# A change to a kernel

A Trainium2 kernel in raw Bass. Each change is traced through the code before it is run; then its result is given, and at the end why.

## The inputs

From the reference program:

~~~python
D_MODEL = 2048
BATCH = 1
SEQ = 256
DEPTH = 1
MIX_WIDTH = D_MODEL
ATT_WIDTH = MIX_WIDTH // 2
HGRN_WIDTH = MIX_WIDTH - ATT_WIDTH
HEAD_DIM = 128
N_ATT_HEADS = ATT_WIDTH // HEAD_DIM
N_KV_GROUPS = 2
HEADS_PER_GROUP = N_ATT_HEADS // N_KV_GROUPS
KV_WIDTH = N_KV_GROUPS * HEAD_DIM
CMP_BLOCK = 32
CMP_STRIDE = 16
SEL_BLOCK = 64
N_SEL = 16
WINDOW = 512
Q_BLOCK = 64
FORCE_BONUS = 1.0e4
ROPE_THETA = 10000.0
HGRN_HEAD_DIM = 128
N_HGRN_HEADS = HGRN_WIDTH // HGRN_HEAD_DIM
HGRN_CHUNK = 64
N_EXPERT_GROUPS = 4
EXPERTS_PER_GROUP = 8
N_EXPERTS = N_EXPERT_GROUPS * EXPERTS_PER_GROUP
EXPERT_TOP_K = 2
D_EXPERT = 512
IN_COLS = ATT_WIDTH + 6 * KV_WIDTH + 3 * N_ATT_HEADS + 4 * HGRN_WIDTH
EPS = 1e-6
kernel_name = 'hybrid_nsa_hgrn2_hmoe_block'
_drawn_inputs = setup_inputs
def setup_inputs(seed: int = 0) -> dict:
    key = jax.random.key(seed)
    ks = jax.random.split(key, 32)
    f32 = jnp.float32
    def nrm(k, shape, scale):
        return jax.random.normal(k, shape, f32) * scale
    L, D = DEPTH, D_MODEL
    offset = jax.random.randint(ks[2], (BATCH, 1), 0, 1024, dtype=jnp.int32)
    return {
        'x': nrm(ks[0], (BATCH, SEQ, D), 1.0),
        'c': nrm(ks[1], (BATCH, D), 1.0),
        'positions': offset + jnp.arange(SEQ, dtype=jnp.int32)[None, :],
        'w_ada': nrm(ks[3], (L, D, 6 * D), 0.5 * D ** -0.5),
        'b_ada': nrm(ks[4], (L, 6 * D), 0.02),
        'g_pre_mix': 1.0 + nrm(ks[5], (L, D), 0.05),
        'g_post_mix': 1.0 + nrm(ks[6], (L, D), 0.05),
        'g_pre_ffn': 1.0 + nrm(ks[7], (L, D), 0.05),
        'g_post_ffn': 1.0 + nrm(ks[8], (L, D), 0.05),
        'w_in': nrm(ks[9], (L, D, IN_COLS), D ** -0.5),
        'w_out': nrm(ks[10], (L, MIX_WIDTH, D), MIX_WIDTH ** -0.5),
        'cmp_pe_k': nrm(ks[11], (L, CMP_BLOCK, HEAD_DIM), 0.02),
        'cmp_w1_k': nrm(ks[12], (L, CMP_BLOCK * HEAD_DIM, HEAD_DIM), (CMP_BLOCK * HEAD_DIM) ** -0.5),
        'cmp_w2_k': nrm(ks[13], (L, HEAD_DIM, HEAD_DIM), HEAD_DIM ** -0.5),
        'cmp_pe_v': nrm(ks[14], (L, CMP_BLOCK, HEAD_DIM), 0.02),
        'cmp_w1_v': nrm(ks[15], (L, CMP_BLOCK * HEAD_DIM, HEAD_DIM), (CMP_BLOCK * HEAD_DIM) ** -0.5),
        'cmp_w2_v': nrm(ks[16], (L, HEAD_DIM, HEAD_DIM), HEAD_DIM ** -0.5),
        'hgrn_lb_logits': nrm(ks[17], (L + 1, HGRN_WIDTH), 0.5),
        'hgrn_g_norm': 1.0 + nrm(ks[18], (L, HGRN_WIDTH), 0.05),
        'w_group': nrm(ks[19], (L, D, N_EXPERT_GROUPS), D ** -0.5),
        'b_group': nrm(ks[20], (L, N_EXPERT_GROUPS), 0.01),
        'w_router': nrm(ks[21], (L, D, N_EXPERTS), D ** -0.5),
        'b_router': nrm(ks[22], (L, N_EXPERTS), 0.01),
        'w_gate': nrm(ks[23], (L, N_EXPERT_GROUPS, EXPERTS_PER_GROUP, D, D_EXPERT), D ** -0.5),
        'w_up': nrm(ks[24], (L, N_EXPERT_GROUPS, EXPERTS_PER_GROUP, D, D_EXPERT), D ** -0.5),
        'w_down': nrm(ks[25], (L, N_EXPERT_GROUPS, EXPERTS_PER_GROUP, D_EXPERT, D), D_EXPERT ** -0.5),
    }
def setup_inputs(seed=0):
    import zlib
    import numpy as np
    out = dict(_drawn_inputs(seed))
    spreads = {}
    factors = {'g_post_ffn': 3.885,
     'cmp_pe_k': 64.0,
     'cmp_pe_v': 8.0,
     'b_group': 3.158,
     'b_router': 6.414}
    for name, (base, spread) in spreads.items():
        noise = np.random.default_rng([zlib.crc32(name.encode()), seed]).standard_normal(out[name].shape)
        drawn = base * np.exp(spread * noise) if base else spread * noise
        out[name] = jnp.asarray(drawn.astype(out[name].dtype))
    for name, factor in factors.items():
        out[name] = (out[name] * factor).astype(out[name].dtype)
    return out
~~~

## The kernel

This version passes the check below. Parts that the changes do not touch are left out, as marked.

~~~python
from contextlib import ExitStack
import numpy as np
import concourse.bass as bass
from concourse import mybir
ALU = mybir.AluOpType
ACT = mybir.ActivationFunctionType
AX = mybir.AxisListType.X
F32 = mybir.dt.float32
I32 = mybir.dt.int32
U32 = mybir.dt.uint32
P = 128
D = 2048
S = 256
TT = S // P
# ... lines 15 to 17 left out
KVG = 2
BLK = 512
NC_CMP = 15
CMP_LEN, CMP_STRIDE = 32, 16
NGRP, EPG = 4, 8
NE = NGRP * EPG
FE = 512
CAP = 64
EPS = 1e-6
# ... lines 27 to 35 left out
TQ, TKC, TVC, THQ, THF, TKS, TKW = 0, 8, 10, 12, 20, 28, 30
# ... lines 37 to 62 left out
    for tt in range(TT):
        tok = tt * P + r[:, None]
        c = np.arange(16)[None, :]
        seen = (c < NC_CMP) & (c * CMP_STRIDE + CMP_LEN - 1 <= tok)
        t[:, C_CNEG + 16 * tt:C_CNEG + 16 * tt + 16] = np.where(seen, 0.0, NEG)
        t[:, C_C01 + 16 * tt:C_C01 + 16 * tt + 16] = seen
    t[:, C_IOTA:C_IOTA + 64] = np.arange(64)[None, :]
    t[:, C_SUM:C_SUM + 160] = (r % 32)[:, None] == (np.arange(160) % 32)[None, :]
    t[:, C_TWO:C_TWO + 36] = r[:, None] % 64 == np.arange(36)[None, :]
    inv = (np.float32(10000.0) ** (-np.arange(0, HD, 2, dtype=np.float32) / np.float32(HD))).astype(np.float32)
    t[:, C_INVF] = np.concatenate([inv, inv])
    return t
STAGES = {
    "tensor_stages": ["vectors_T", "gates_mm", "gates_T", "rec", "cmp_out", "cmp_scores", "pcT", "gains_T", "logits_mm",
                      "logits_T", "ranks", "over_sum"],
    "scalar_stages": ["silc_ready", "x_sd", "lb_exp", "trig", "h_ready_act", "gates_sig", "forget_sig", "q_and_g_silu",
                      "forget_log", "rec_squares", "rec_sd", "cmp_silu", "pc_exp", "y_sd", "x2_sd",
# ... lines 80 to 87 stand in the diff
class Signal:
    def __init__(self, sem):
        self.sem = sem
        self.n = 0
class Lane:
    def __init__(self, eng, own):
        self.eng = eng
        self.own = own
        self.last = None
    def do(self, ins, sig=None):
        sig = sig or self.own
        ins.then_inc(sig.sem, 1)
        sig.n = sig.n + 1
        self.last = (sig, sig.n)
# ... lines 102 to 119 stand in the diff
        def sb(name, shape, dt=F32):
            return ctx.enter_context(nc.sbuf_tensor(name, shape, dt))
        sems = {}
        def sig(name):
            if name in STAGE_OF:
                stages, n = STAGE_OF[name]
                counted = sig(stages)
                assert counted.n == n - 1, name
                return counted
            if name not in sems:
                sems[name] = Signal(ctx.enter_context(nc.semaphore(name)))
            return sems[name]
        def wait(eng, name, n=1):
            if name in STAGE_OF:
                name, n = STAGE_OF[name]
            eng.wait_ge(sig(name).sem, n)
        def inc(ins, name):
            counted = sig(name)
            ins.then_inc(counted.sem, 1)
            counted.n = counted.n + 1
        ring = sb("ring", [P, HB, 8, BLK])
        RX = sb("RX", [P, 4096])
        RH = sb("RH", [P, 4096])
        RT = sb("RT", [P, 32, 256])
        RN = sb("RN", [P, 5120])
# ... lines 145 to 151 left out
        ones = sb("ones", [P, P])
# ... lines 153 to 157 left out
        rti = sb("rti", [P, 16], U32)
        cwo = sb("cwo", [P, TT, NE])
        wk = sb("wk", [P, TT, 2])
        flag = sb("flag", [P, 1], I32)
# ... lines 162 to 168 left out
        rt = silf[:, 0:256]
# ... lines 170 to 198 left out
        hid = RN[:, 2304:2816]
# ... lines 200 to 205 left out
        dhid, dsil, dhidT = hid, sil, RN[:, 0:512]
        GB = [4, 5, 6]
        posi = RG[:, 0, 3 * S:4 * S].bitcast(I32)
        bank = [ctx.enter_context(nc.psum_tensor(f"bank{i}", [P, BLK], F32)) for i in range(8)]
# ... lines 210 to 222 left out
        def _(sp):
            def send(s, src, name=None, value=0):
                if name:
                    wait(sp, name, value)
                dst = half(s)
                if src.shape[1] == CMP_LEN:
                    dst = ring[:, s, :, :].rearrange("p a b -> p (a b)").rearrange("p (a b) -> p a b", a=CMP_LEN)
                sp.dma_start(dst, src).then_inc(sig(f"landed{s}").sem, 16)
# ... lines 231 to 288 left out
            wait(sp, "flag_ready")
            over = nc.sync.value_load(flag[0:1, 0:1], min_val=0, max_val=2 * S)
            wait(sp, "expert_used", NE * HB)
            with sp.If(over > 0):
                with sp.Fori(0, NE) as e:
# ... lines 294 to 298 left out
                    sp.sem_inc(sig("dense_here").sem, 1)
            with sp.Else():
                sp.nop()
            wait(sp, "out0")
            sp.dma_start(out[0:P, :], x_t[:, 0, :]).then_inc(sig("stored").sem, 16)
            wait(sp, "out1")
# ... lines 305 to 307 left out
        def _(pe):
            mm = nc.tensor.matmul
# ... lines 310 to 318 left out
            inc(last, "vectors_T")
# ... lines 320 to 329 left out
            def ada_sum(t, slot, n, b=0):
                pe.wait_ge(sig("part_copied").sem, part_number(n)) if not isinstance(n, int) or n > 0 else None
                for r in range(4):
                    if r % 2 == 0:
                        landed(2 * slot + r // 2, t)
                    for j in range(4):
                        k = 4 * r + j
                        last = mm(bank[b][32 * j:32 * j + 32, :], silc[:, k, :], ring[:, 2 * slot + k // 8, k % 8, :],
# ... lines 338 to 341 left out
            def ada_cols(n, steps=None):
# ... lines 343 to 348 left out
                for j in range(4):
                    last = mm(bank[7][:, j * P:(j + 1) * P], part[:, j * P:(j + 1) * P], ones[:, :], start=True, stop=True)
# ... lines 351 to 363 left out
            for k in range(KT):
                last = mm(bank[5][0:N_GATES, 0:S], wg24[:, k, :], hT[:, k, :], start=k == 0, stop=k == KT - 1)
            inc(last, "gates_mm")
            def fill_feature_tile(s0, t, c, b, n, release, full=None):
                if n is not None:
                    pe.wait_ge(sig(f"taken{b}").sem, n + 1)
                for k in range(KT):
                    if k % 8 == 0:
                        landed(s0 + k // 8, t)
                    last = mm(bank[b][:, 0:S], ring[:, s0 + k // 8, k % 8, c:c + P], hT[:, k, :], start=k == 0, stop=k == KT - 1)
# ... lines 374 to 379 left out
            def fill_token_tile(s0, t, c, w, tt, b, n, release, src, full=None):
                if n is not None:
                    pe.wait_ge(sig(f"taken{b}").sem, n + 1)
                for k in range(KT):
                    if k % 8 == 0:
                        landed(s0 + k // 8, t)
                    last = mm(bank[b][:, 0:w], src(k)[:, tt * P:(tt + 1) * P], ring[:, s0 + k // 8, k % 8, c:c + w],
# ... lines 387 to 410 left out
            inc(last, "gates_T")
# ... lines 412 to 426 left out
            def level(n):
# ... lines 428 to 436 left out
                if s == 128:
                    for h in range(NH):
                        last = mm(bank[3 + h // 4][:, (h % 4) * P:(h % 4 + 1) * P], z[:, h, 0:P], z[:, h, P:S], start=True, stop=True)
                elif s == 64:
                    for tt in range(TT):
                        for h in range(NH):
                            t0 = tt * P
                            last = mm(bank[5 + tt][0:64, h * 64:(h + 1) * 64], z[:, h, t0:t0 + 64], z[:, h, t0 + 64:t0 + P],
                                      start=True, stop=True)
                elif s == 32:
                    for h in range(NH):
                        for tt in range(TT):
                            for q in range(2):
                                t0 = tt * P + q * 64
                                last = mm(bank[3][64 * q:64 * q + 32, (tt * NH + h) * 32:(tt * NH + h + 1) * 32],
                                          z[:, h, t0:t0 + 32], z[:, h, t0 + 32:t0 + 64], start=True, stop=True,
                                          skip_group_check=True)
                else:
                    for h in range(NH):
                        for tt in range(TT):
                            for q in range(4):
# ... lines 458 to 460 left out
                                last = mm(bank[4 + n % 3][32 * q:32 * q + 32, (tt * NH + h) * 32:(tt * NH + h + 1) * 32],
                                          kk, qq, start=True, stop=True, skip_group_check=True)
                last.then_inc(sig("products").sem, 1)
            def rec_out():
                wait(pe, "decay_ready")
                for tt in range(TT):
                    for h in range(NH):
                        o = bank[3 + 2 * tt + h // 4][:, (h % 4) * P:(h % 4 + 1) * P]
                        for jt in range(tt + 1):
                            aT = at[:, h, tt * P:(tt + 1) * P] if jt == 0 else at[:, h, S:S + P]
                            last = mm(o, aT, htok[:, h // 4, jt, (h % 4) * P:(h % 4 + 1) * P], start=jt == 0, stop=jt == tt)
                inc(last, "rec")
# ... lines 473 to 481 left out
            def rope(n):
# ... lines 483 to 488 left out
                last = mm(bank[3 + n % 2][:, :], cst[:, C_ROT:C_ROT + P], RT[:, c0:c0 + 2, :], start=True, stop=True)
# ... lines 490 to 502 left out
            for v in range(2):
# ... lines 504 to 507 left out
                for r in range(8):
                    for j in range(4):
                        q = 4 * r + j
                        last = mm(bank[5 + v][32 * j:32 * j + 32, 0:P], blkv[:, q, :], w1v[:, q, :],
# ... lines 512 to 519 left out
            for v in range(2):
                wait(pe, "cmp_part", v + 1)
                last = mm(bank[5 + v][:, 256:256 + 160], RX[:, 2048 + v * P:2048 + (v + 1) * P], cst[:, C_SUM:C_SUM + 160], start=True, stop=True)
# ... lines 523 to 526 left out
            last = mm(bank[3][:, 0:P], w2[:, 0, :], cmph[:, 0, 0:P], start=True, stop=True)
            for g in range(KVG):
                last = mm(bank[4][:, g * P:(g + 1) * P], cmph[:, 1, 16 * g:16 * g + P], w2[:, 1, :], start=True, stop=True)
            inc(last, "cmp_out")
# ... lines 531 to 536 left out
            for tt in range(TT):
                for h in range(NH):
                    last = mm(bank[2][:, (tt * NH + h) * 16:(tt * NH + h + 1) * 16], RT[:, TQ + h, tt * P:(tt + 1) * P],
                              kcT[:, h // 4, 0:16], start=True, stop=True)
            inc(last, "cmp_scores")
            def scores(h):
                g = h // 4
                for br, tk in enumerate((TKS, TKW)):
# ... lines 545 to 547 left out
                    for tt in range(TT):
                        c0, n = (0, P) if tt == 0 else (P, 2 * P)
                        mm(bank[b][:, c0:c0 + n], RT[:, TQ + h, tt * P:(tt + 1) * P], RT[:, tk + g, 0:n], start=True, stop=False)
                        last = mm(bank[b][:, c0 + n - P:c0 + n], ident, cst[:, C_NEG:C_NEG + P], start=False, stop=True)
# ... lines 552 to 562 left out
            def values(h):
# ... lines 564 to 569 left out
                mm(o[:, 0:S], vc4[32 * (h % 4):32 * (h % 4) + 32, g, :], pcT[32 * (h % 4):32 * (h % 4) + 32, g, :],
                   start=True, stop=False)
                for br in range(2):
                    wait(pe, f"probsT_copied{br}", h + 1)
                    v = vtok[:, br, :, g * P:(g + 1) * P]
                    mm(o[:, 0:S], v[:, 0, :], probsT[:, h % 2, br, 0:S], start=False, stop=False)
                    last = mm(o[:, P:S], v[:, 1, :], probsT[:, h % 2, br, S:S + P], start=False, stop=br == 1)
# ... lines 577 to 583 left out
            inc(last, "pcT")
            wait(pe, "pcT_copied")
# ... lines 586 to 601 left out
            for n in range(4):
                t, pair_ = full_block(OUT0 + n)
                for tt in range(TT):
                    b = 2 * n + tt
                    if b == 2:
                        wait(pe, "gains_ready")
                        inc(tr(bank[7][0:2 * KT, 0:P], gcol, ident), "gains_T")
                    if b == 7:
                        wait(pe, "gains_T_copied")
                    fill_token_tile(2 * pair_, t, 0, BLK, tt, b, None, tt == 1, mixed, "y_half")
            wait(pe, "xn2_ready_act")
            transpose_tokens("xn2_ready", xn2, "x2")
            for half_ in range(2):
                wait(pe, f"x2_copied{half_}", 4)
            wait(pe, "router_in", 32)
            for k in range(KT):
                r0 = 64 * (k % 2)
                last = mm(bank[6][r0:r0 + 36, 0:S], wrt[:, k, :], h2T[:, k, :], start=k < 2, stop=k >= KT - 2,
                          skip_group_check=True)
            inc(last, "logits_mm")
            wait(pe, "logits_biased")
            for tt in range(TT):
                last = mm(bank[7][:, tt * 64:tt * 64 + 36], part[:, tt * P:(tt + 1) * P], cst[:, C_TWO:C_TWO + 36], start=True, stop=True)
            inc(last, "logits_T")
            wait(pe, "chosen")
            mm(bank[7][:, 128:160], cst[:, C_UP:C_UP + P], sel[:, 0, :], start=True, stop=True)
# ... lines 628 to 635 stand in the diff
                    if m >= 3:
                        pe.wait_ge(sig("gathered_used").sem, (n - 1) * 4 + 1)
                    elif not isinstance(n, int):
                        pe.wait_ge(sig("gathered_used").sem, (n - 1) * 4)
                    for k in range(4 * m, 4 * m + 4):
                        for tt in range(TT):
                            last = mm(bank[GB[m % 3]][:, (k % 4) * P:(k % 4 + 1) * P], xn2[:, tt, k * P:(k + 1) * P],
# ... lines 643 to 648 stand in the diff
                pe.wait_ge(sig("rows_copied").sem, n * 4 + 2)
                for i in range(8):
                    if i >= 4:
                        pe.wait_ge(sig("scatter_added").sem, (n - 1) * 8 + (i - 3))
                    tt, c = i // 4, i % 4
                    mm(bank[4 + i % 4][:, :], ohwT[:, tt * P:(tt + 1) * P], rows[:, c * BLK:(c + 1) * BLK],
                       start=True, stop=True).then_inc(sig("scattered").sem, 1)
            def pair(p, gather_next, scatter_last=True):
                for q in range(2):
                    e = p * 2 + q
                    for k in range(KT):
                        if q == 0 and k % 4 == 0:
                            pe.wait_ge(sig("gathered_used").sem, p * 4 + (k // 4 + 1))
                        if k % 8 == 0:
                            for s in range(2):
                                pe.wait_ge(sig(f"expert_landed{2 * (k // 8) + s}").sem, e * 16 + 16)
                        for s in range(2):
                            last = mm(bank[0][64 * s:64 * s + 64, :], tokT[:, k, q * CAP:(q + 1) * CAP],
# ... lines 667 to 681 left out
                    for f in range(4):
                        last = tr(bank[1][:, f * P:(f + 1) * P], hid[:, f * P:(f + 1) * P], ident)
                    last.then_inc(sig("hiddenT").sem, 1)
                    pe.wait_ge(sig("rows_copied").sem, e * 2 + 2)
                    pe.wait_ge(sig("hiddenT_copied").sem, e + 1)
                    for k in range(4):
# ... lines 688 to 690 left out
                        for n in (0, 2, 1, 3):
                            last = mm(bank[2 + n % 2][64 * (n // 2):64 * (n // 2) + 64, :], hidT[:, k * CAP:(k + 1) * CAP],
# ... lines 693 to 700 left out
            wait(pe, "flag_ready")
            over = nc.tensor.value_load(flag[0:1, 0:1], min_val=0, max_val=2 * S)
            with pe.If(over > 0):
                wait(pe, "rows_copied", 2 * NE + 2)
                wait(pe, "gathered_used", 4 * (NE // 2))
                wait(pe, "scatter_added", 8 * (NE // 2))
                pe.sem_inc(sig("dense_used").sem, 1)
                with pe.Fori(0, NE) as e:
                    pe.wait_ge(sig("dense_here").sem, e + 1)
                    for tt in range(TT):
                        c = e * 2 + tt
                        for s in range(2):
                            for k in range(KT):
                                last = mm(bank[s][:, :], h2T[:, k, tt * P:(tt + 1) * P], ring[:, 2 * (k // 8) + s, k % 8, :],
# ... lines 715 to 721 left out
                        for n in range(4):
                            for k in range(4):
                                wdn = ring[:, 4 + k // 2, :, :].rearrange("p (k a) b -> p k (a b)", k=2)[:, k % 2, :]
                                last = mm(bank[4 + n][:, :], dhidT[:, k * P:(k + 1) * P], wdn[:, n * BLK:(n + 1) * BLK],
# ... lines 726 to 728 left out
                    pe.sem_inc(sig("dense_used").sem, 1)
# ... lines 730 to 733 left out
        def _(act):
            lane = Lane(act, sig("act_steps"))
            do, settle = lane.do, lane.settle
# ... lines 737 to 746 left out
            act.sem_inc(sig("small_loads_sent").sem, 1)
# ... lines 748 to 751 left out
            act.dma_start(brt[0:NGRP, :], a["b_group"]).then_inc(sig("brt_in").sem, 16)
            act.dma_start(brt[NGRP:36, :], a["b_router"]).then_inc(sig("brt_in").sem, 16)
# ... lines 754 to 761 left out
            def copy_transposed(tag, dst):
                for m in range(0, 8, 2):
                    wait(act, f"{tag}_T", m + 1)
                    do(fn(dst[:, 2 * m:2 * m + 2, :], bank[1 + m % 4][:, :], ACT.Copy), sig(f"{tag}_copied0"))
            copy_transposed("x1", hT)
            def modulate(dst, which, ready):
                for k in (0, 1, 4, 5, 8, 9, 12, 13):
                    do(fn(dst[:, k, :], dst[:, k, :], ACT.Identity, bias=aff[:, 2 * which + 1, k:k + 1],
# ... lines 770 to 775 left out
            settle()
            modulate(hT, 0, "h_ready_act")
            for b in (1, 3):
                act.sem_inc(sig(f"taken{b}").sem, 1)
            wait(act, "gates_mm")
            do(fn(gsig, bank[5][0:N_GATES, 0:S], ACT.Sigmoid), sig("gates_sig"))
            settle()
            act.sem_inc(sig("taken5").sem, 1)
            def take(b, name, value, dst, src):
                act.wait_ge(sig(name).sem, value)
                fn(dst, src, ACT.Copy).then_inc(sig(f"taken{b}").sem, 1)
# ... lines 787 to 790 left out
            with act.Fori(0, 4) as i:
                for m in range(4):
                    dst = RT[:, bass.ds(i * 4 + THQ + m, 1), :]
                    if m < 3:
                        take(1 + m, f"full{1 + m}", i + 1, dst, bank[1 + m][:, 0:S])
                    else:
                        take(4, "ring_used", i * 4 + (USED["HGRN"] + 2), dst, bank[4][:, 0:S])
# ... lines 798 to 802 left out
            def take_tile(j):
# ... lines 804 to 808 left out
                dst = RT[:, j, :] if blk < 3 else RT[:, {3: TKS, 4: TKW}[blk] + m, :] if m < 2 else vtok[:, blk - 3, m - 2, :]
                do(fn(dst, bank[TILE_BANKS[m]][:, 0:S], ACT.Copy), sig("tile_taken"))
# ... lines 811 to 879 left out
            wait(act, "y_var")
# ... lines 881 to 884 left out
            wait(act, "x2_var")
            do(fn(st[:, 4:6], st[:, 4:6], ACT.Sqrt), sig("x2_sd"))
            wait(act, "x2_rstd")
            do(fn(xn2[:, 1, :], x_t[:, 1, :], ACT.Copy, scale=st[:, 5:6]), sig("xn2_ready_act"))
            wait(act, "aff2_ready")
# ... lines 890 to 894 left out
            wait(act, "group_shift")
            for tt in range(TT):
                do(fn(rt[:, 208 + 4 * tt:212 + 4 * tt], rt[:, 36 * tt:36 * tt + 4], ACT.Exp, bias=rt[:, 216 + tt:217 + tt],
                      accum_out=rt[:, 218 + tt:219 + tt]))
            do(fn(rt[:, 220:222], rt[:, 220:222], ACT.Exp), sig("route_exp"))
            act.sem_inc(sig("rows_copied").sem, 1)
            with act.Fori(0, NE // 2) as p:
                for q in range(2):
# ... lines 903 to 914 left out
                    ins.then_inc(sig("rows_copied").sem, 1)
            wait(act, "flag_ready")
            over = nc.scalar.value_load(flag[0:1, 0:1], min_val=0, max_val=2 * S)
# ... lines 918 to 929 left out
            wait(act, "ysum_var")
            do(fn(st[:, 8:10], st[:, 8:10], ACT.Sqrt), sig("ysum_sd"))
        @block.gpsimd
        def _(pool):
            inc(nc.gpsimd.memset(silc[:, :, :], 0.0), "silc_zero")
            inc(nc.gpsimd.memset(ones[:, :], 1.0), "ones_ready")
# ... lines 936 to 940 left out
            inc(nc.gpsimd.memset(at[:, :, :], 0.0), "at_zero")
            wait(pool, "gains_T_copied")
# ... lines 943 to 948 left out
                src = gain_rows[n * KT:(n + 1) * KT, :].rearrange("(o k) p -> o (k p)", o=1).to_broadcast([P, D])
                pool.dma_start(RG[:, n, :], src).then_inc(sig("gains_in").sem, 16)
            for tt in range(TT):
                pool.dma_start(x_t[:, tt, :], a["x"][tt * P:(tt + 1) * P, :]).then_inc(sig(f"x_again{tt}").sem, 16)
            pool.dma_start(wrt[:, :, 0:NGRP], a["w_group"].rearrange("(k p) c -> p k c", p=P)).then_inc(sig("router_in").sem, 16)
            pool.dma_start(wrt[:, :, NGRP:36], a["w_router"].rearrange("(k p) c -> p k c", p=P)).then_inc(sig("router_in").sem, 16)
            wait(pool, "ring_used", USED["FULL"] + 2 * (OUT0 + 4))
            inc(nc.gpsimd.memset(ysum, 0.0), "ysum_zero")
        @block.vector
        def _(dve):
            lane = Lane(dve, sig("dve_steps"))
            do, settle = lane.do, lane.settle
            v = nc.vector
            ts, tt_op, stt = v.tensor_scalar, v.tensor_tensor, v.scalar_tensor_tensor
# ... lines 963 to 970 stand in the diff
                dve.sem_inc(sig(f"taken{b}").sem, 1)
            def ada_part(n, used_value, b=0):
                dve.wait_ge(sig("ring_used").sem, used_value)
                if not isinstance(n, int) or n > 0:
                    dve.wait_ge(sig("mod_cols").sem, n)
                v.tensor_copy(part[:, :], bank[b][:, :]).then_inc(sig("part_copied").sem, 1)
            def ada_mod(n):
                dve.wait_ge(sig("mod_cols").sem, n + 1)
                v.tensor_copy(mod[:, bass.ds(n * 4, 4)], bank[7][:, :].rearrange("p (j c) -> p j c", j=4)[:, :, 0])\
                    .then_inc(sig("mod_copied").sem, 1)
            def copy_transposed(tag, dst):
                for m in range(1, 8, 2):
                    wait(dve, f"{tag}_T", m + 1)
                    do(v.tensor_copy(dst[:, 2 * m:2 * m + 2, :], bank[1 + m % 4][:, :]), sig(f"{tag}_copied1"))
# ... lines 985 to 987 left out
            step(ts(st[:, 2:4], st[:, 0:2], 1.0 / D, EPS, ALU.mult, ALU.add), "x_var")
            wait(dve, "x_sd")
            step(v.reciprocal(st[:, 6:8], st[:, 4:6]))
            ada_part(1, 4)
            ada_mod(1)
            for tt in range(TT):
                do(ts(x_t[:, tt, :], x_t[:, tt, :], st[:, 6 + tt:7 + tt], None, ALU.mult), sig("xn_ready") if tt else None)
# ... lines 995 to 998 left out
            settle()
            angf, turns, turni = RG[:, 0, 0:S], RG[:, 0, S:2 * S], RG[:, 0, 2 * S:3 * S].bitcast(I32)
            step(v.tensor_copy(angf, posi))
            step(ts(angf, angf, cst[:, C_INVF:C_INVF + 1], None, ALU.mult))
            for dst, quarter, shift in ((sinT, 0.0, 0.0), (cosT, 0.25, float(np.pi / 2))):
                step(ts(turns, angf, float(1.0 / (2 * np.pi)), quarter, ALU.mult, ALU.add))
                step(v.tensor_copy(turni, turns))
                step(v.tensor_copy(turns, turni))
                step(stt(dst[:, :], turns, -TWO_PI_HI, angf, ALU.mult, ALU.add))
                step(stt(dst[:, :], turns, -TWO_PI_MID, dst[:, :], ALU.mult, ALU.add))
                step(stt(dst[:, :], turns, -TWO_PI_LO, dst[:, :], ALU.mult, ALU.add))
                step(ts(dst[:, :], dst[:, :], shift, PI_SAFE, ALU.add, ALU.min))
                step(ts(dst[:, :], dst[:, :], -PI_SAFE, None, ALU.max), "angles" if quarter else None)
            l0, l1 = vec[:, 1, V_LB0:V_LB0 + NH], vec[:, 1, V_LB1:V_LB1 + NH]
            lb, lb1 = lbc[:, 0, :], lbc[:, 1, :]
            step(tt_op(lbc[:, 2, :], l0, l1, ALU.max))
            step(tt_op(lb, l0, lbc[:, 2, :], ALU.subtract))
            step(tt_op(lb1, l1, lbc[:, 2, :], ALU.subtract), "lb_logits")
# ... lines 1017 to 1019 left out
            def affine(which, gpre, c_shift, ready):
                bada = vec[:, 0, V_BADA:V_BADA + 6 * KT]
                scale, shift = aff[:, 2 * which, :], aff[:, 2 * which + 1, :]
                do(tt_op(shift, mod[:, c_shift:c_shift + KT], bada[:, c_shift:c_shift + KT], ALU.add))
                step(tt_op(scale, mod[:, c_shift + KT:c_shift + 2 * KT], bada[:, c_shift + KT:c_shift + 2 * KT], ALU.add))
                step(stt(scale, scale, 1.0, gpre, ALU.add, ALU.mult), ready)
            wait(dve, "mod_copied", ADA_DVE)
            affine(0, vec[:, 0, V_GPRE1:V_GPRE1 + KT], 0, "aff1_ready")
            def modulate(dst, which, ready):
                for k in (2, 3, 6, 7, 10, 11, 14, 15):
                    do(ts(dst[:, k, :], dst[:, k, :], aff[:, 2 * which, k:k + 1], aff[:, 2 * which + 1, k:k + 1],
                          ALU.mult, ALU.add), sig(ready) if k == KT - 1 else None)
            modulate(hT, 0, "h_ready_dve")
            with dve.Fori(0, 4) as i:
                for j in range(2):
                    t = i * 2 + (LAND["HGRN"][0] + j)
                    dve.wait_ge(sig("mod_cols").sem, i * 2 + (ADA_DVE + j))
                    for k in range(KT):
# ... lines 1038 to 1040 left out
                        if k == 0:
                            ins = ts(part[:, :], w, silc[:, k, 0:1], None, ALU.mult)
                        else:
                            dve.wait_ge(sig("ada_steps").sem, i * 32 + (16 * j + k))
                            ins = stt(part[:, :], w, silc[:, k, 0:1], part[:, :], ALU.mult, ALU.add)
# ... lines 1046 to 1049 left out
            step(tt_op(lbc[:, 2, :], lb, lb1, ALU.add))
            step(v.reciprocal(lbc[:, 2, :], lbc[:, 2, :]))
            step(tt_op(lb, lb, lbc[:, 2, :], ALU.mult))
            step(ts(lb1, lb, -1.0, 1.0, ALU.mult, ALU.add))
            wait(dve, "forget_sig")
            fT = RT[:, THF:THF + NH, :]
            for h in range(NH):
                do(ts(fT[:, h, :], fT[:, h, :], lb1[:, h:h + 1], lb[:, h:h + 1], ALU.mult, ALU.add))
            settle()
            step(ts(kT[:, :, :], fT, -1.0, 1.0, ALU.mult, ALU.add), "forget_ready")
            wait(dve, "forget_log")
            wait(dve, "ones_ready")
            for h in range(NH):
                do(v.tensor_tensor_scan(out=fT[:, h, :], data0=ones[:, 0:1].broadcast_to([P, S]), data1=fT[:, h, :],
                                        initial=0.0, op0=ALU.mult, op1=ALU.add))
            settle()
            wait(dve, "q_and_g_silu")
            wait(dve, "g_norm_in", 16)
            for tt in range(TT):
                g_t = htok[:, 2:4, tt, :]
                do(tt_op(g_t, g_t, gnorm.rearrange("p (i c) -> p i c", i=2), ALU.mult))
# ... lines 1071 to 1076 left out
            def spans(n):
# ... lines 1078 to 1083 left out
                do(tt_op(zl, mid, bl, ALU.subtract))
                do(tt_op(zr, br, mid, ALU.subtract), sig("spans"))
            def factors(n):
# ... lines 1087 to 1089 left out
                do(tt_op(zl, zl, halves(kflat, s)[0], ALU.mult))
                do(tt_op(zr, zr, halves(qflat, s)[1], ALU.mult), sig("factors"))
            def products(n):
# ... lines 1093 to 1108 left out
                else:
# ... lines 1110 to 1112 left out
                    dst = (acc if n == 3 else acc_new).rearrange("p (m i) -> p m i", m=16)
                    step(tt_op(dst, src, mask, ALU.mult), "products_used")
                    if n > 3:
                        step(tt_op(acc, acc, acc_new, ALU.add))
# ... lines 1117 to 1132 left out
            step(ts(st[:, 0:16], st[:, 0:16], 1.0 / HD, EPS, ALU.mult, ALU.add), "rec_var")
            wait(dve, "rec_sd")
            step(v.reciprocal(st[:, 0:16], st[:, 0:16]))
            for tt in range(TT):
                for h in range(NH):
                    n = tt * NH + h
                    do(stt(orec[:, tt, h * P:(h + 1) * P], bank[3 + 2 * tt + h // 4][:, (h % 4) * P:(h % 4 + 1) * P],
# ... lines 1140 to 1146 left out
            for n, (c0, j) in enumerate(ROPE_TILES):
# ... lines 1148 to 1150 left out
                step(tt_op(tmp, bank[3 + n % 2][:, :].rearrange("p (a t) -> p a t", a=2), sin2, ALU.mult), "roped_mul")
                step(tt_op(RT[:, c0:c0 + 2, :], RT[:, c0:c0 + 2, :], cos2, ALU.mult))
                step(tt_op(RT[:, c0:c0 + 2, :], RT[:, c0:c0 + 2, :], tmp, ALU.add), "roped")
            wait(dve, "tile_taken", 12)
            for w, (src, pe0) in enumerate(((TKC, V_PEK), (TVC, V_PEV))):
                dst = RX[:, w * 1024:(w + 1) * 1024].rearrange("p (q g c) -> p q g c", q=CMP_LEN, g=KVG)
                step(v.memset(dst[:, :, :, NC_CMP:16], 0.0))
                for g in range(KVG):
                    strided = RT[:, src + g, :].rearrange("p (c q) -> p q c", q=CMP_STRIDE)
                    for hf in range(2):
                        pos = vec[:, 1, pe0 + 16 * hf:pe0 + 16 * hf + 16].rearrange("p (q o) -> p q o", o=1)\
                            .broadcast_to([P, CMP_STRIDE, NC_CMP])
                        do(tt_op(dst[:, 16 * hf:16 * hf + 16, g, 0:NC_CMP], strided[:, :, hf:hf + NC_CMP], pos, ALU.add),
# ... lines 1164 to 1182 left out
            step(tt_op(cs, bank[2][:, 0:256].rearrange("p (t h c) -> p t h c", t=TT, h=NH), per_block(C_CNEG), ALU.add))
            step(v.reduce_max(st[:, 48:64], cs2, AX))
            step(tt_op(cs2, cs2, bcast(48), ALU.subtract), "pc_shifted")
            wait(dve, "pc_exp")
            step(tt_op(cs, cs, per_block(C_C01), ALU.mult))
            step(v.reduce_sum(st[:, 48:64], cs2, AX))
            step(ts(st[:, 48:64], st[:, 48:64], 1e-30, None, ALU.max))
            step(v.reciprocal(st[:, 48:64], st[:, 48:64]))
            step(tt_op(st[:, 48:64].rearrange("p (t h) -> p t h", t=TT), st[:, 48:64].rearrange("p (t h) -> p t h", t=TT),
                       gts[:, :, :].rearrange("p t (h b) -> p t h b", b=3)[:, :, :, 0], ALU.mult))
            step(v.memset(pcp[:, :, :], 0.0))
            step(tt_op(pcp[:, :, :].rearrange("p t (h c) -> p (t h) c", c=32)[:, :, 0:16], cs2, bcast(48), ALU.mult), "pc_ready")
            ada_block(2)
            def maxima(h):
# ... lines 1197 to 1203 left out
                settle()
                step(ts(st[:, s0:s0 + 4], st[:, s0:s0 + 4], SCALE, None, ALU.mult), "maxima")
            maxima(0)
            wait(dve, "pcT")
            do(v.tensor_copy(pcT[:, :, :], bank[1][:, :].rearrange("p (g t) -> p g t", g=KVG)), sig("pcT_copied"))
            for h in range(NH):
# ... lines 1210 to 1214 left out
                step(v.reciprocal(st[:, s0 + 8:s0 + 12], st[:, s0 + 4:s0 + 8]))
                step(tt_op(st[:, s0 + 8:s0 + 12].rearrange("p (b t) -> p b t", b=2), st[:, s0 + 8:s0 + 12].rearrange("p (b t) -> p b t", b=2),
                           gts[:, :, 3 * h + 1:3 * h + 3].rearrange("p t b -> p b t"), ALU.mult))
                for br in range(2):
                    for tt in range(TT):
                        c0, n = (0, P) if tt == 0 else (P, 2 * P)
                        w = probs[:, h % 2, br, c0:c0 + n]
                        do(ts(w, w, st[:, s0 + 8 + 2 * br + tt:s0 + 9 + 2 * br + tt], None, ALU.mult), sig("probs") if tt else None)
# ... lines 1223 to 1229 left out
            affine(1, vec[:, 1, V_GPRE2:V_GPRE2 + KT], 3 * KT, "aff2_ready")
# ... lines 1231 to 1233 left out
            step(tt_op(gain, both, bada, ALU.add))
            step(tt_op(gain, gain, vec[:, 1, V_GPOST1:V_GPOST1 + 2 * KT].rearrange("p (n k) -> p n k", n=2), ALU.mult), "gains_ready")
            wait(dve, "gains_T")
            step(v.tensor_copy(part[0:2 * KT, 0:P], bank[7][0:2 * KT, 0:P]), "gains_T_copied")
            wait(dve, "gains_in", 32)
            for n in range(4):
                for tt in range(TT):
                    wait(dve, "y_squares", 2 * n + tt + 1)
                    if n == 3 and tt == 1:
                        step(v.reduce_sum(st[:, 2:4], st[:, 20:28].rearrange("p (t n) -> p t n", t=TT), AX))
                        step(ts(st[:, 2:4], st[:, 2:4], 1.0 / D, EPS, ALU.mult, ALU.add), "y_var")
                    w = slice(n * BLK, (n + 1) * BLK)
                    do(tt_op(y[:, tt, w], bank[2 * n + tt][:, :], RG[:, 0, w], ALU.mult), sig("y_copied"))
            wait(dve, "y_sd")
            step(v.reciprocal(st[:, 2:4], st[:, 2:4]))
            for tt in range(TT):
                wait(dve, f"x_again{tt}", 16)
                do(stt(x_t[:, tt, :], y[:, tt, :], st[:, 2 + tt:3 + tt], x_t[:, tt, :], ALU.mult, ALU.add), sig("x2_ready"))
            wait(dve, "x2_squares", 2)
            step(ts(st[:, 4:6], st[:, 4:6], 1.0 / D, EPS, ALU.mult, ALU.add), "x2_var")
            wait(dve, "x2_sd")
            step(v.reciprocal(st[:, 4:6], st[:, 4:6]), "x2_rstd")
            do(ts(xn2[:, 0, :], x_t[:, 0, :], st[:, 4:5], None, ALU.mult), sig("xn2_ready"))
            for m in range(1, 8, 2):
                wait(dve, "x2_T", m + 1)
                for k in (2 * m, 2 * m + 1):
                    do(ts(h2T[:, k, :], bank[1 + m % 4][:, (k % 2) * S:(k % 2 + 1) * S], aff[:, 2, k:k + 1], aff[:, 3, k:k + 1],
                          ALU.mult, ALU.add), sig("x2_copied1") if k % 2 else None)
# ... lines 1262 to 1265 left out
            step(ts(part[0:36, 0:S], bank[6][0:36, 0:S], brt[:, 0:1], None, ALU.add), "logits_biased")
            wait(dve, "logits_T")
            step(v.tensor_copy(rt[:, 0:72].rearrange("p (t c) -> p t c", t=TT),
                               bank[7][:, 0:128].rearrange("p (t c) -> p t c", t=TT)[:, :, 0:36]))
            iota = cst[:, C_IOTA:C_IOTA + 64]
            step(v.memset(rt[:, 72:104], -3.0e38))
            top, sl = rt[:, 104:120], rt[:, 120:136]
            num = rt[:, 224:232]
            groups8 = rt[:, 72:88].rearrange("p (t c) -> p t c", t=TT)
            step(v.tensor_copy(groups8[:, :, 0:NGRP], rt[:, 0:72].rearrange("p (t c) -> p t c", t=TT)[:, :, 0:NGRP]))
            for tt in range(TT):
                do(v.max(top[:, 8 * tt:8 * tt + 8], groups8[:, tt, :]))
            settle()
            for tt in range(TT):
                do(v.max_index(rti[:, 8 * tt:8 * tt + 8], top[:, 8 * tt:8 * tt + 8], groups8[:, tt, :]))
            settle()
            two = top.rearrange("p (t c) -> p t c", t=TT)
# ... lines 1283 to 1297 stand in the diff
                step(stt(num[:, 2 + 2 * k:4 + 2 * k], num[:, 0:2], float(EPG), num[:, 2 + 2 * k:4 + 2 * k], ALU.mult, ALU.add))
            oh = onehots
            for tt in range(TT):
                for k in range(2):
# ... lines 1302 to 1313 stand in the diff
                if not first:
                    dve.wait_ge(sig("gathered").sem, (n - 1) * 4)
                for tt in range(TT):
                    for q in range(2):
                        e = (n - 1) * 2 + q
                        ins = ts(onehot[:, tt, q * CAP:(q + 1) * CAP], iota, rank[:, tt, bass.ds(e, 1)], sel[:, tt, bass.ds(e, 1)],
                                 ALU.is_equal, ALU.mult)
# ... lines 1321 to 1326 stand in the diff
            over_rt = rt[:, 0:64].rearrange("p (t e) -> p t e", t=TT)
# ... lines 1328 to 1338 stand in the diff
                for tt in range(TT):
                    for q in range(2):
                        e = (n - 1) * 2 + q
                        ins = ts(ohw[:, tt, q * CAP:(q + 1) * CAP], iota, rank[:, tt, bass.ds(e, 1)], cw[:, tt, bass.ds(e, 1)],
                                 ALU.is_equal, ALU.mult)
                ins.then_inc(sig("ohw").sem, 1)
            def add_scattered(n):
                for i in range(8):
                    dve.wait_ge(sig("scattered").sem, (n - 1) * 8 + (i + 1))
                    w = ysum[:, i // 4, (i % 4) * BLK:(i % 4 + 1) * BLK]
                    tt_op(w, w, bank[4 + i % 4][:, :], ALU.add).then_inc(sig("scatter_added").sem, 1)
            def tokens(n):
                for m in range(4):
                    dve.wait_ge(sig("gathered").sem, (n - 1) * 4 + (m + 1))
                    for k in range(4 * m, 4 * m + 4):
                        ins = ts(tokT[:, k, :], bank[GB[m % 3]][:, (k % 4) * P:(k % 4 + 1) * P], aff[:, 2, k:k + 1], aff[:, 3, k:k + 1],
                                 ALU.mult, ALU.add)
                    ins.then_inc(sig("gathered_used").sem, 1)
            def pair(p, gather_next, scatter_last=True):
                for q in range(2):
                    e = p * 2 + q
                    if q == 0:
                        weighted_onehot(p + 1)
                    if q == 1 and gather_next:
                        onehot_pair(p + 2, False)
                    dve.wait_ge(sig("silu").sem, e + 1)
                    tt_op(hid[0:64, :], bank[0][64:128, :], sil[64:128, :], ALU.mult).then_inc(sig("hidden").sem, 1)
                    if q == 0 and scatter_last:
                        add_scattered(p)
                    if q == 1 and gather_next:
                        tokens(p + 2)
                    dve.wait_ge(sig("expert_used").sem, e * HB + 6)
                    for n in range(2):
# ... lines 1372 to 1377 stand in the diff
                pair(p, True)
            pair(NE // 2 - 1, False)
            add_scattered(NE // 2)
            wait(dve, "scatter_added", 8 * (NE // 2))
            over = nc.vector.value_load(flag[0:1, 0:1], min_val=0, max_val=2 * S)
            with dve.If(over > 0):
                with dve.Fori(0, NE) as e:
                    for tt in range(TT):
                        c = e * 2 + tt
                        dve.wait_ge(sig("dense_silu").sem, c + 1)
                        stt(dhid[:, :], bank[1][:, :], cwo[:, tt, bass.ds(e, 1)], dsil[:, :], ALU.mult, ALU.mult)\
                            .then_inc(sig("dense_hid").sem, 1)
                        dve.wait_ge(sig("dense_T").sem, c + 1)
                        v.tensor_copy(dhidT[:, :], bank[2][:, :]).then_inc(sig("dense_T_copied").sem, 1)
                        dve.wait_ge(sig("dense_down").sem, c + 1)
                        for n in range(4):
                            w = ysum[:, tt, n * BLK:(n + 1) * BLK]
                            ins = tt_op(w, w, bank[4 + n][:, :], ALU.add)
# ... lines 1396 to 1399 left out
            dve.sem_inc(sig("ysum_ready").sem, 1)
            for tt in range(TT):
                do(tt_op(y[:, tt, :], ysum[:, tt, :], RG[:, 1, :], ALU.mult))
            wait(dve, "ysum_squares", 2)
            step(ts(st[:, 8:10], st[:, 8:10], 1.0 / D, EPS, ALU.mult, ALU.add), "ysum_var")
            wait(dve, "ysum_sd")
            step(v.reciprocal(st[:, 8:10], st[:, 8:10]))
            for tt in range(TT):
                do(stt(x_t[:, tt, :], y[:, tt, :], st[:, 8 + tt:9 + tt], x_t[:, tt, :], ALU.mult, ALU.add), sig(f"out{tt}"))
def kernel(**inputs):
    import concourse.bacc as _bacc
    from concourse.bass_utils import run_bass_kernel_spmd as _run
    lay = {k: np.ascontiguousarray(v) for k, v in inputs.items()}
    arrays = {
# ... lines 1414 to 1423 left out
        "b_group": lay["b_group"].reshape(NGRP, 1),
# ... lines 1425 to 1436 left out
    for name, arr in arrays.items():
# ... lines 1438 to 1443 left out
~~~

## The check

Each version is built for the chip and then run in the instruction-level simulator with its race detector on. The run must end, and the outputs must be finite and agree with the reference within bounds. A version can fail by a data race, a semaphore race, a deadlock, NaN or inf, wrong values, a read of memory that it has not written, or a refusal by the build. The simulator fills memory that was never written with NaN and refuses most reads of bytes that still belong to an earlier tile.

## Change 1, to the kernel above

~~~diff
--- before.py
+++ after.py
@@ -80,8 +80,8 @@
                       "xn2_ready_act", "route_exp", "ysum_sd"],
     "vector_stages": ["vec_ready", "x_var", "xn_ready", "angles", "lb_logits", "aff1_ready", "h_ready_dve", "gates_ready",
                       "forget_ready", "decay_ready", "rec_var", "kc_ready", "vc_ready", "pc_shifted", "pc_ready",
-                      "pcT_copied", "aff2_ready", "gains_ready", "gains_T_copied", "y_var", "x2_var", "x2_rstd", "xn2_ready", "logits_biased", "group_shift", "chosen", "over_counted",
-                      "over_read", "ysum_var", "out0", "out1"],
+                      "pcT_copied", "aff2_ready", "gains_ready", "gains_T_copied", "y_var", "x2_var", "x2_rstd", "xn2_ready",
+                      "logits_biased", "group_shift", "chosen", "over_counted", "over_read", "ysum_var", "out0", "out1"],
     "gpsimd_stages": ["silc_zero", "ones_ready", "at_zero", "ysum_zero"],
 }
 STAGE_OF = {name: (sem, n + 1) for sem, names in STAGES.items() for n, name in enumerate(names)}
@@ -102,18 +102,6 @@
     def settle(self):
         sig, n = self.last
         self.eng.wait_ge(sig.sem, n)
-    def begin_loop(self, i, per):
-        self.bases = {s: s.n for s in per}
-        self.per = per
-        self.i = i
-        for s in per:
-            s.n = s.n + i * per[s]
-        self.starts = {s: s.n for s in per}
-        self.last = None
-    def end_loop(self, iters):
-        for s, k in self.per.items():
-            s.n = self.bases[s] + iters * k
-        self.last = (self.own, self.own.n)
 def block_kernel(nc, a, out):
     gain_rows = nc.dram_tensor("gain_rows", [2 * KT, P], F32, kind="Internal").ap()
     with ExitStack() as ctx:
@@ -628,8 +616,6 @@
             mm(bank[7][:, 160:192], ones[:, :], sel[:, 0, :], start=True, stop=False)
             last = mm(bank[7][:, 160:192], cst[:, C_UP:C_UP + P], sel[:, 1, :], start=False, stop=True)
             inc(last, "ranks")
-            wait(pe, "over_counted")
-            inc(mm(bank[7][:, 192:193], ones[:, :], rt[:, 200:201], start=True, stop=True), "over_sum")
             def gather(n):
                 pe.wait_ge(sig("onehot").sem, n)
                 for m in range(4):
@@ -643,6 +629,8 @@
                                       onehot[:, tt, :], start=tt == 0, stop=tt == TT - 1)
                     last.then_inc(sig("gathered").sem, 1)
             gather(1)
+            wait(pe, "over_counted")
+            inc(mm(bank[7][:, 192:193], ones[:, :], rt[:, 200:201], start=True, stop=True), "over_sum")
             wait(pe, "over_read")
             def scatter(n):
                 pe.wait_ge(sig("ohwT_copied").sem, n)
@@ -963,8 +951,6 @@
             def step(ins, name=None):
                 do(ins, sig(name) if name else None)
                 settle()
-            def rstd(dst, squares, n, var, sd):
-                step(ts(dst, squares, 1.0 / n, EPS, ALU.mult, ALU.add), var)
             wait(dve, "vectors_T")
             do(v.tensor_copy(vec[:, :, :], bank[0][:, 0:2 * P]), sig("vec_ready"))
             for b in (2, 4, 6):
@@ -1283,15 +1269,24 @@
             twoi = rti[:, :].rearrange("p (t c) -> p t c", t=TT)
             do(ts(rt[:, 216:218], two[:, :, 0], -1.0, None, ALU.mult))
             step(v.tensor_copy(num[:, 0:2], twoi[:, :, 0]))
-            for tt in range(TT):
-                le = rt[:, 36 * tt + 4:36 * tt + 36]
-                step(ts(rt[:, 240:244], iota[:, 0:NGRP], num[:, tt:tt + 1], None, ALU.is_equal))
-                step(ts(sl[:, 8 * tt:8 * tt + 8], le[:, 0:8], rt[:, 240:241], None, ALU.mult))
-                for g in range(1, NGRP):
-                    step(stt(sl[:, 8 * tt:8 * tt + 8], le[:, 8 * g:8 * g + 8], rt[:, 240 + g:241 + g], sl[:, 8 * tt:8 * tt + 8],
-                             ALU.mult, ALU.add))
-                step(v.max(top[:, 8 * tt:8 * tt + 8], sl[:, 8 * tt:8 * tt + 8]))
-                step(v.max_index(rti[:, 8 * tt:8 * tt + 8], top[:, 8 * tt:8 * tt + 8], sl[:, 8 * tt:8 * tt + 8]))
+            le = [rt[:, 36 * tt + 4:36 * tt + 36] for tt in range(TT)]
+            is_group = [rt[:, 240 + 4 * tt:244 + 4 * tt] for tt in range(TT)]
+            chosen_le = [sl[:, 8 * tt:8 * tt + 8] for tt in range(TT)]
+            for tt in range(TT):
+                do(ts(is_group[tt], iota[:, 0:NGRP], num[:, tt:tt + 1], None, ALU.is_equal))
+            settle()
+            for g in range(NGRP):
+                for tt in range(TT):
+                    x8, here = le[tt][:, 8 * g:8 * g + 8], is_group[tt][:, g:g + 1]
+                    do(ts(chosen_le[tt], x8, here, None, ALU.mult) if g == 0 else
+                       stt(chosen_le[tt], x8, here, chosen_le[tt], ALU.mult, ALU.add))
+                settle()
+            for tt in range(TT):
+                do(v.max(top[:, 8 * tt:8 * tt + 8], chosen_le[tt]))
+            settle()
+            for tt in range(TT):
+                do(v.max_index(rti[:, 8 * tt:8 * tt + 8], top[:, 8 * tt:8 * tt + 8], chosen_le[tt]))
+            settle()
             step(tt_op(rt[:, 220:222], two[:, :, 1], two[:, :, 0], ALU.subtract), "group_shift")
             for k in range(2):
                 step(v.tensor_copy(num[:, 2 + 2 * k:4 + 2 * k], twoi[:, :, k]))
@@ -1302,12 +1297,6 @@
                     do(ts(oh[:, tt, k, :], iota[:, 0:NE], num[:, 2 + 2 * k + tt:3 + 2 * k + tt], None, ALU.is_equal))
             settle()
             step(tt_op(sel[:, :, :], oh[:, :, 0, :], oh[:, :, 1, :], ALU.add), "chosen")
-            wait(dve, "route_exp")
-            step(v.reciprocal(rt[:, 218:220], rt[:, 218:220]))
-            step(ts(rt[:, 222:224], rt[:, 220:222], 1.0, None, ALU.add))
-            step(v.reciprocal(rt[:, 222:224], rt[:, 222:224]))
-            step(tt_op(wk[:, :, 0], rt[:, 218:220], rt[:, 222:224], ALU.mult))
-            step(tt_op(wk[:, :, 1], wk[:, :, 0], rt[:, 220:222], ALU.mult))
             wait(dve, "ranks")
             step(v.tensor_copy(rank[:, :, :], bank[7][:, 128:192].rearrange("p (t e) -> p t e", t=TT)))
             def onehot_pair(n, first):
@@ -1321,6 +1310,12 @@
                         if tt and q:
                             ins.then_inc(sig("onehot").sem, 1)
             onehot_pair(1, True)
+            wait(dve, "route_exp")
+            step(v.reciprocal(rt[:, 218:220], rt[:, 218:220]))
+            step(ts(rt[:, 222:224], rt[:, 220:222], 1.0, None, ALU.add))
+            step(v.reciprocal(rt[:, 222:224], rt[:, 222:224]))
+            step(tt_op(wk[:, :, 0], rt[:, 218:220], rt[:, 222:224], ALU.mult))
+            step(tt_op(wk[:, :, 1], wk[:, :, 0], rt[:, 220:222], ALU.mult))
             for tt in range(TT):
                 step(ts(cw[:, tt, :], oh[:, tt, 0, :], wk[:, tt, 0:1], None, ALU.mult))
                 step(stt(cw[:, tt, :], oh[:, tt, 1, :], wk[:, tt, 1:2], cw[:, tt, :], ALU.mult, ALU.add))
@@ -1328,11 +1323,6 @@
             step(stt(over_rt, rank[:, :, :], float(CAP), sel[:, :, :], ALU.is_ge, ALU.mult))
             step(v.reduce_sum(rt[:, 200:201], rt[:, 0:64], AX), "over_counted")
             step(stt(cwo[:, :, :], rank[:, :, :], float(CAP), cw, ALU.is_ge, ALU.mult))
-            wait(dve, "over_sum")
-            step(v.tensor_copy(flag[:, :], bank[7][:, 192:193]), "over_read")
-            step(v.memset(hid[64:128, :], 0.0))
-            dve.sem_inc(sig("rows_copied").sem, 1)
-            dve.sem_inc(sig("flag_ready").sem, 1)
             def weighted_onehot(n):
                 if not isinstance(n, int) or n > 1:
                     dve.wait_ge(sig("ohwT").sem, n - 1)
@@ -1372,6 +1362,11 @@
                         ins = v.tensor_copy(rows[64 * q:64 * q + 64, n * 1024 + BLK:(n + 1) * 1024], bank[3][64 * n:64 * n + 64, :])
                     ins.then_inc(sig("rows_copied").sem, 1)
             tokens(1)
+            wait(dve, "over_sum")
+            step(v.tensor_copy(flag[:, :], bank[7][:, 192:193]), "over_read")
+            step(v.memset(hid[64:128, :], 0.0))
+            dve.sem_inc(sig("rows_copied").sem, 1)
+            dve.sem_inc(sig("flag_ready").sem, 1)
             wait(dve, "ysum_zero")
             pair(0, True, False)
             with dve.Fori(1, NE // 2 - 1) as p:
~~~

### Trace

1. The diff, hunk by hunk.
 - `STAGES`: the `vector_stages` list is re-wrapped.
 - `Lane`: `begin_loop` and `end_loop` go.
 - PE: `wait(pe, "over_counted")` and the `over_sum` matmul (bank 7, column 192) move from before `gather(1)` to after it.
 - DVE: the helper `rstd` goes.
 - DVE routing: the per-`tt` chain is interleaved, touching `rt[:, 240:248]`, `sl`, `top` and `rti`.
 - DVE: the `route_exp` wait and the `wk` arithmetic move from after `chosen` to after `onehot_pair(1, True)`.
 - DVE: the `over_sum` wait, `flag` copy, `hid` memset and increments of `rows_copied` and `flag_ready` move from before `weighted_onehot` to after `tokens(1)`.

2. Stage list. The old tail is `logits_biased, group_shift, chosen, over_counted, over_read, ysum_var, out0, out1`, and the new tail is identical. `sig` asserts `counted.n == n - 1`, so increments must be traced in list order. On DVE the new order is `group_shift`, `chosen`, `over_counted` (the `reduce_sum`), then `over_read` after `tokens(1)`. It agrees. On PE it is `ranks`, then `over_sum`. `gather` only increments `gathered`, which is not a stage. The assertion holds.

3. Removed helpers. The printed loops use `act.Fori`, `dve.Fori`, `pe.Fori` and `sp.Fori`, and the variances are written out as `ts(..., 1.0 / D, EPS, ...)`, or with `1.0 / HD` for `rec_var`. No printed line calls `begin_loop`, `end_loop` or `rstd`. Callers in left-out lines cannot be judged.

4. Could PE and DVE now wait on each other? PE runs `gather(1)`: it waits `onehot >= 1`, and m = 0, 1, 2 fill banks 4, 5, 6, with `gathered` reaching 3. At m = 3 it waits `gathered_used >= (1-1)*4+1 = 1` before reusing bank 4. DVE gives `onehot` = 1 in `onehot_pair(1, True)`, then computes `wk`, `cw`, `over_counted`, `cwo`, and enters `tokens(1)`. Its m = 0 waits `gathered >= 1`, already met, and raises `gathered_used` to 1. PE finishes m = 3, `gathered` = 4, and DVE finishes with `gathered_used` = 4. PE then waits `over_counted`, which DVE raised before `tokens(1)`, and issues `over_sum`. DVE waits `over_sum`, copies `flag`, and raises `over_read`, which PE awaits. Every wait points to something already reachable.
 A half-applied move would have hung: with the DVE wait for `over_sum` left before `tokens(1)`, PE would have stood at m = 3. Both halves moved, so the cycle is absent.

5. Does the wait for `route_exp` create a cycle? ACT waits `group_shift`, does its exponentials, and raises `route_exp`; it needs neither `ranks` nor `onehot`. DVE reaches `group_shift` first. No cycle.

6. Bank 7. PE writes columns 128:160 and 160:192 for `ranks`. DVE waits `ranks` and copies 128:192 with `step`, which settles. `over_counted` is raised later, so PE's write of column 192 comes after that read. `start=True` there clears the bank's bits, as the Trainium skill's PSUM page says of `first_mm`, but both rank groups are closed and read. While `over_sum` runs, DVE may be in `tokens(1)`, reading `bank[GB[m % 3]]`: banks 4, 5, 6 only. No collision. The later bank 7 writers, `scatter` among them, stand behind `wait(pe, "over_read")`; DVE's read of 192:193 precedes that.

7. Does `rt[:, 200:201]` survive until the later matmul? After `over_counted`, DVE writes `cwo`, an `sb` of its own, then `tokT`. The declaration of `tokT` is left out. It holds 16 slices of 128 values, 2048 per partition. `rt` is 256 columns of `silf`, whose declaration is also left out. No printed line places `tokT` on them. The next DVE work that could reuse those columns, `pair(0)`, comes after the `over_sum` wait.

8. Interleaved routing. `le[0]` = columns 4:36, `le[1]` = 40:72; `sl` is 120:136, giving 120:128 and 128:136; `top` is 104:120. `is_group` is 240:244 and 244:248, against `num` = 224:232 and `rt` = 256 columns. Nothing overlaps, and 244:248 is written by the first pair of `do` calls before it is read.
 - `num[:, 0:2]` is written by a `step`, settled.
 - g = 0: both `ts` write `chosen_le`, then `settle()`. All these increments go to `dve_steps`, so waiting for the last count includes the earlier one.
 - g = 1, 2, 3: `stt` reads and writes its own `tt`'s eight columns, settled after each g. The arithmetic and its order per token are as before.
 - `max` for both, settle; `max_index` for both, settle; then `group_shift` reads `top`.
 The needed read-after-write waits are present; the Trainium skill's VectorE page says the DRAIN alone would not make them safe.

9. Old contents of `top` and `rti`: `rt[:, 216:218]` takes the negated group maximum and `num[:, 0:2]` the group index. The first is a `do` on the same semaphore and the following `step` waits for the higher count, so both are complete before `max` and `max_index` overwrite.

10. What runs beside ACT's exponentials now? ACT reads `rt` 0:4, 36:40 and 216:218 and writes 208:222. Before `route_exp`, DVE touches `num` 224:232, `oh`, `sel`, `rank` and `onehot`. The risky write is `over_rt`, `rt[:, 0:64]`, which would destroy ACT's inputs. It stands after the moved `wait(dve, "route_exp")`, and so do all reads of 218:222 and writes of 222:224. Placement of `rank` and `onehot` is left out; their earlier ACT users are covered, since DVE waited `logits_T`, and PE waited `x2_copied0` at 4 before the logits.

11. Does `onehot_pair(1, True)` need `wk`? It uses `iota`, `rank` and `sel` only, all settled. Outside its own arithmetic, `wk` is first read by the `cw` lines, after its new place.

12. The moved flag block. `rows_copied` needs one from ACT and one from DVE before PE's `e * 2 + 2` = 2 at e = 0; DVE gives its one before `pair(0, True, False)`. DVE's first wait in `pair` that needs PE output is `silu`, later, and PE passes `over_read` first. The printed ACT loop increments follow each expert, whose down projection needs that 2, so no loop increment can stand in for it.
 `hid[64:128, :]` is cleared before DVE's first `hidden` increment, hence before PE's transpose over 128 rows. Does `tokens(1)` collide with the clearing? It should not: `tokT` and `hid` are both live through every pair, so they must lie apart. `flag_ready` is raised after the settled `flag` copy, and the value loads on SP, PE and ACT wait for it; DVE loads in its own order after a settled write.

13. Weighing. No fault was found in the printed lines. The riskiest new access is the late `over_sum` matmul, with PE writing bank 7 and reading `rt[:, 200:201]` while DVE runs `tokens(1)`; `GB = [4, 5, 6]` closes the bank side, `wait(pe, "over_counted")` the data side. Unseen aliases and unseen callers of removed helpers remain. The forecast is a pass.

Verdict before the run: it passes the check (chance of passing: 92 in 100).

### Result

The version passed the check.

## Why change 1 passed

A near version deadlocked:

~~~text
DeadlockException: Deadlock detected!
simulate(): machine quiescent with 43 timeline(s) still parked — deadlock:
  core 0 I-2465: parked on SemWait { wait: SyncWait { sync_type: semaphore, id: 180, ant_name: Some("gathered_used"), wait_mode: sem_ge_imm, wait_value: Some(1), wait_reg: None }, receive_overhead_ns: 29 }
  core 0 I-3582: parked on SemWait { wait: SyncWait { sync_type: semaphore, id: 116, ant_name: Some("expert_used"), wait_mode: sem_ge_reg, wait_value: None, wait_reg: Some("Activation_tmp_3579") }, receive_overhead_ns: 8 }
[cut]
~~~

From that version to this one:

~~~diff
--- before.py
+++ after.py
@@ -1324,9 +1324,4 @@
             step(v.reduce_sum(rt[:, 200:201], rt[:, 0:64], AX), "over_counted")
             step(stt(cwo[:, :, :], rank[:, :, :], float(CAP), cw, ALU.is_ge, ALU.mult))
-            wait(dve, "over_sum")
-            step(v.tensor_copy(flag[:, :], bank[7][:, 192:193]), "over_read")
-            step(v.memset(hid[64:128, :], 0.0))
-            dve.sem_inc(sig("rows_copied").sem, 1)
-            dve.sem_inc(sig("flag_ready").sem, 1)
             def weighted_onehot(n):
                 if not isinstance(n, int) or n > 1:
@@ -1368,4 +1363,9 @@
                     ins.then_inc(sig("rows_copied").sem, 1)
             tokens(1)
+            wait(dve, "over_sum")
+            step(v.tensor_copy(flag[:, :], bank[7][:, 192:193]), "over_read")
+            step(v.memset(hid[64:128, :], 0.0))
+            dve.sem_inc(sig("rows_copied").sem, 1)
+            dve.sem_inc(sig("flag_ready").sem, 1)
             wait(dve, "ysum_zero")
             pair(0, True, False)
~~~

The move was most likely to break between PE and DVE. `gather(1)` has four groups but `GB = [4, 5, 6]` gives three banks, so at m = 3 PE waits for `gathered_used >= (1 - 1) * 4 + 1` = 1. Only DVE's `tokens(1)` raises it there. PE now issues `over_sum` after `gather(1)`, so DVE must run `tokens(1)` before `wait(dve, "over_sum")`. It does: after the first token group PE finishes m = 3, `over_counted` is already up, and `over_sum`, the `flag` copy and `over_read` follow.

The near version left DVE's wait before `tokens(1)`. Its message shows I-2465 parked on `gathered_used` with `wait_value: Some(1)`, which is PE's m = 3. DVE was then likely at the `over_sum` wait, though the printed part does not show it; the `expert_used` wait with an Activation register is later work held up behind.

The rule comes from the code's own waits: a wait must not stand before the work that its producer needs. Before the change, both `over_sum` on PE and DVE's wait stood ahead of gather and tokens, so no cycle existed.

The trace in hindsight. The forecast was right. Step 4 decided it, and it also described the near version's deadlock: "PE would have stood at m = 3".
Step 10 is false where it says ACT "writes 208:222". The printed lines write 208:216, 218:220 and 220:222; 216:218 is only read, as bias. ACT also reads 220:222. The conclusion stands, since the overwrite by `over_rt` and the reads of 218:222 follow the `route_exp` wait.
Steps 3, 7, 10 and 12 rested partly on left-out lines: callers of removed helpers, placement of `tokT`, `rank` and `onehot`, and what ACT's loop increments follow. The pass settles these for the simulator; a chip run is not run.

To carry over. When a matmul and the wait for it move past a loop that reuses a few PSUM banks, follow both engines' new orders to the first bank reuse, and check that the consumer drains that loop before waiting for the moved matmul.
